# A change to a kernel

A Trainium2 kernel in raw Bass. Each change is traced through the code before it is run; then its result is given, and at the end why.

## The inputs

From the reference program:

~~~python
D_MODEL = 1024
BATCH = 1
SEQ = 256
DEPTH = 1
DEC_BATCH = 8
DEC_SEQ = 16
PAST_LEN = 128
CHUNK = 64
HEAD_DIM = 64
N_HEADS_A = D_MODEL // (2 * HEAD_DIM)
N_HEADS_B = D_MODEL // (2 * HEAD_DIM)
IDX_HEADS = 8
IDX_DIM = 32
TOPK_MAX = 256
QBLK = 128
BAND_PREV = 8
BAND_PAST = BAND_PREV * CHUNK
BAND_W = BAND_PAST + CHUNK
REL_CLIP = 128
PEER_HEADS = 8
PEER_DQ = 256
N_KEYS = 128
N_EXPERTS = N_KEYS * N_KEYS
PEER_TOPK = 16
PEER_BLK = 128
ROPE_THETA = 10000.0
EPS = 1e-6
NEG = -1e30
COL_SIZES = (N_HEADS_A * HEAD_DIM, N_HEADS_A * HEAD_DIM, N_HEADS_A * HEAD_DIM,
             IDX_HEADS * IDX_DIM, IDX_DIM, IDX_HEADS,
             N_HEADS_B * HEAD_DIM, N_HEADS_B * HEAD_DIM, N_HEADS_B * HEAD_DIM,
             2 * D_MODEL)
D_IN = sum(COL_SIZES)
kernel_name = 'chunk_hybrid_dsa_band_peer_step'
_drawn_inputs = setup_inputs
def setup_inputs(seed: int = 0) -> dict:
    key = jax.random.key(seed)
    ks = jax.random.split(key, 24)
    f32 = jnp.float32
    band_rows = min(BAND_PAST, PAST_LEN)
    wa = N_HEADS_A * HEAD_DIM
    wb = N_HEADS_B * HEAD_DIM
    def nrm(k, shape, scale):
        return jax.random.normal(k, shape, f32) * scale
    def gain(k, n):
        return 1.0 + 0.05 * jax.random.normal(k, (DEPTH, n), f32)
    return {
        'x_prompt': nrm(ks[0], (BATCH, SEQ, D_MODEL), 1.0),
        'x_sample': nrm(ks[1], (DEC_BATCH, DEC_SEQ, D_MODEL), 1.0),
        'cache_a_k': nrm(ks[2], (DEPTH, DEC_BATCH, PAST_LEN, N_HEADS_A, HEAD_DIM), 1.0),
        'cache_a_v': nrm(ks[3], (DEPTH, DEC_BATCH, PAST_LEN, N_HEADS_A, HEAD_DIM), 1.0),
        'cache_a_ik': nrm(ks[4], (DEPTH, DEC_BATCH, PAST_LEN, IDX_DIM), 1.0),
        'cache_b_k': nrm(ks[5], (DEPTH, DEC_BATCH, band_rows, N_HEADS_B, HEAD_DIM), 1.0),
        'cache_b_v': nrm(ks[6], (DEPTH, DEC_BATCH, band_rows, N_HEADS_B, HEAD_DIM), 1.0),
        'g_attn': gain(ks[7], D_MODEL),
        'w_in': nrm(ks[8], (DEPTH, D_MODEL, D_IN), D_MODEL ** -0.5),
        'g_qa': gain(ks[9], HEAD_DIM),
        'g_ka': gain(ks[10], HEAD_DIM),
        'g_ik': gain(ks[11], IDX_DIM),
        'g_qb': gain(ks[12], HEAD_DIM),
        'g_kb': gain(ks[13], HEAD_DIM),
        'rel_bias': nrm(ks[14], (DEPTH, N_HEADS_B, 2 * REL_CLIP + 1), 0.1),
        'w_br_a': nrm(ks[15], (DEPTH, wa, D_MODEL), wa ** -0.5),
        'w_br_b': nrm(ks[16], (DEPTH, wb, D_MODEL), wb ** -0.5),
        'w_out': nrm(ks[17], (DEPTH, D_MODEL, D_MODEL), D_MODEL ** -0.5),
        'g_ffn': gain(ks[18], D_MODEL),
        'w_pq': nrm(ks[19], (DEPTH, D_MODEL, PEER_HEADS * PEER_DQ), D_MODEL ** -0.5),
        'peer_c1': nrm(ks[20], (DEPTH, N_KEYS, PEER_DQ // 2), (PEER_DQ // 2) ** -0.5),
        'peer_c2': nrm(ks[21], (DEPTH, N_KEYS, PEER_DQ // 2), (PEER_DQ // 2) ** -0.5),
        'peer_u': nrm(ks[22], (DEPTH, N_EXPERTS, D_MODEL), D_MODEL ** -0.5),
        'peer_v': nrm(ks[23], (DEPTH, N_EXPERTS, D_MODEL), PEER_HEADS ** -0.5),
    }
def setup_inputs(seed=0):
    import zlib
    import numpy as np
    out = dict(_drawn_inputs(seed))
    spreads = {}
    factors = {'g_qa': 3.381, 'g_qb': 4.853, 'rel_bias': 3.209}
    for name, (base, spread) in spreads.items():
        noise = np.random.default_rng([zlib.crc32(name.encode()), seed]).standard_normal(out[name].shape)
        drawn = base * np.exp(spread * noise) if base else spread * noise
        out[name] = __import__('jax').numpy.asarray(drawn.astype(out[name].dtype))
    for name, factor in factors.items():
        out[name] = (out[name] * factor).astype(out[name].dtype)
    return out
~~~

## The kernel

This version passes the check below. Parts that the changes do not touch are left out, as marked.

~~~python
from contextlib import ExitStack
import numpy as np
import concourse.bass as bass
from concourse import mybir
F32 = mybir.dt.float32
U32 = mybir.dt.uint32
ALU = mybir.AluOpType
ACT = mybir.ActivationFunctionType
AX = mybir.AxisListType.X
P = 128
D = 1024
DC = D // P
TILES = 3
SAMPLE = 2
# ... lines 15 to 18 left out
IH, ID = 8, 32
# ... lines 20 to 22 left out
SLOTS = PEER_H * PEER_K
# ... lines 24 to 26 left out
PAD = -2e30
BQ_COL = 1832
GATE_COL = 3368
GROUPS = [("aq", 0, 512), ("ak", 512, 512), ("ix", 1536, 296), ("av", 1024, 512),
          ("bq", BQ_COL, 512), ("bk", BQ_COL + 512, 512), ("bv", BQ_COL + 1024, 512)]
GROUPS += [(f"gate{n}", GATE_COL + 512 * n, 512) for n in range(4)]
NG = len(GROUPS)
SEEN = [128, 256, 256]
SELECT = [64, 64, 36]
HALF = 4
# ... lines 37 to 43 stand in the diff
                 ix, ikrep, loads, w0):
        self.name, self.tiles, self.n, self.w0 = name, tiles, len(tiles), w0
# ... lines 46 to 59 stand in the diff
    with ExitStack() as ctx:
        def sb(name, shape, dt=F32):
            return ctx.enter_context(nc.sbuf_tensor(name, shape, dt))
        def psum(name, shape):
            return ctx.enter_context(nc.psum_tensor(name, shape, F32))
        sems, counts = {}, {}
        def S(name):
            if name not in sems:
                sems[name] = ctx.enter_context(nc.semaphore(name))
                counts[name] = 0
            return sems[name]
# ... lines 71 to 84 left out
        rows_ring = sb("rows_ring", [P, (HALF + VRING) * D])
# ... lines 86 to 88 left out
        h2 = sb("h2", [P, TILES, D])
# ... lines 90 to 100 left out
        diag = sb("diag", [P, VRING, P])
# ... lines 102 to 110 left out
        gate = sb("gate", [P, TILES, SLOTS])
        staged = sb("staged", [P, 2, HALF], U32)
        dots = sb("dots", [P, 2, HALF])
        gelu = sb("gelu", [P, 2, HALF])
        wexp = sb("wexp", [P, 2, HALF])
# ... lines 116 to 143 left out
        ubuf = rows_ring[:, 0:HALF * D].rearrange("p (s c) -> p s c", s=HALF)
        vbuf = rows_ring[:, HALF * D:].rearrange("p (s c) -> p s c", s=VRING)
# ... lines 146 to 163 left out
        G0 = group("prompt", [0, 1], qkv0, rows_ring[:, 6144:8192].rearrange("p (c n) -> p c n", c=DC),
                   shared[:, 0:2048], shared[:, 0:2048], prob[:, 0:D], [shared[:, 2048:4096], shared[:, 4096:6144]],
                   shared[:, 0:2048].rearrange("p (c n) -> p c n", c=DC), sc, trans, accum, LOADS, 0)
        G1 = group("sample", [SAMPLE], qkv1[:, :], hT1[:, :, :], qk1[:, :], qk1[:, :], shared[:, 0:D],
# ... lines 168 to 180 left out
        def load_of(G, name):
            return G.w0 + G.loads.index(name)
# ... lines 183 to 198 left out
        def to_all_rows(row):
            return bass.AP(tensor=row.tensor, offset=row.offset, ap=[[0, P], [1, row.shape[-1]]])
        for G in (G0, G1):
# ... lines 202 to 205 left out
            G.batches += [("index", t) for t in every]
# ... lines 207 to 215 left out
            G.batches += [("h2", t, half) for t in every for half in range(2)]
        bs = [b for b in G1.batches if b[0] in "qk" and b[1] == 1]
        rest = [b for b in G1.batches if b not in bs]
        k = rest.index(("prob", 0, 0, 0))
        G1.batches = rest[:k] + bs + rest[k:]
        def batch(G, *key):
            return G.batches.index(key)
# ... lines 223 to 244 left out
        def _(sp):
            for t in range(TILES):
                src = i["x_prompt"][0, cols(t), :] if t < SAMPLE else i["x_sample"].rearrange("b s c -> (b s) c")
# ... lines 248 to 257 left out
            sp.dma_start(rbias, bass.AP(tensor=i["rel_bias"].tensor, offset=i["rel_bias"].offset,
# ... lines 259 to 262 left out
            def load_bias(kind, rows, keys, first, counted):
                for odd in range(2):
                    src = bass.AP(tensor=bias_rows.tensor, offset=bias_rows.offset + odd * EXT + first,
# ... lines 266 to 269 left out
            for n in range(2):
                sp.dma_start(h2[:, 0, n * P:n * P + P], i[f"peer_c{n + 1}"][0]).then_inc(S("centroids_in"), 16)
# ... lines 272 to 278 left out
            def cache_load(what, n):
                br, hp = divmod(n, PAIRS)
                src = i[f"cache_{'ab'[br]}_{what}"][0].rearrange("b k h d -> k b (h d)")[:, :, hp * P:hp * P + P]
# ... lines 282 to 289 left out
            for G in (G0, G1):
                names = [name for name, _, _ in GROUPS]
                for n in range(2 if G is G0 else 0, 7 if G is G1 else NG):
# ... lines 293 to 296 left out
                if G is G1:
# ... lines 298 to 312 left out
                    for n in range(7, NG):
# ... lines 314 to 320 left out
                weights(G, "br_a", f"{G.name}_group_done", G.n * (NG - 1))
                weights(G, "br_b", f"{G.name}_group_done", G.n * NG)
# ... lines 323 to 325 left out
                for name, (signalled, value) in zip(G.loads[NG + 2:], before):
                    weights(G, name, f"{G.name}_{signalled}", value)
            for t in range(TILES):
                sp.wait_ge(S("y_ready"), t + 1)
                dst = o["y_prompt"][0, cols(t), :] if t < SAMPLE else o["y_sample"].rearrange("b s c -> (b s) c")
# ... lines 331 to 333 left out
        def _(pool):
# ... lines 335 to 349 left out
            def inverse_rms(src, dst, n, width, signalled):
                chain(pool, pool.tensor_scalar(src, src, 1.0 / width, EPS, ALU.mult, ALU.add), "pool_step")
# ... lines 352 to 354 left out
                inverse_rms(ssx[:, 0, t:t + 1], rsx[:, 0, t:t + 1], 1, D, "row_scale")
            def steps(G):
                def store(src, name, width):
                    dst = o[f"{name}_{G.name}"]
                    if G is G1:
                        dst = dst[0].rearrange("b t h d -> (b t) (h d)" if width > ID else "b t d -> (b t) d")
                        pool.dma_start(dst, src[:, 0, 0:width]).then_inc(S("state_stored"), 16)
                        return
                    dst = dst[0, 0].rearrange("t h d -> t (h d)") if width > ID else dst[0, 0]
                    pool.dma_start(dst.rearrange("(t p) c -> p t c", p=P), src[:, :, 0:width]).then_inc(
# ... lines 365 to 377 stand in the diff
                    elif name in ("aq", "ak", "bq", "bk"):
                        ready += 1
                        if name[1] == "k":
                            pool.wait_ge(to(G, "heads_ready"), ready)
                            store(G.qkv[:, where[name]], f"{name[0]}_k", 512)
# ... lines 383 to 389 stand in the diff
            for _ in steps(G0):
                pass
            u_rows, v_rows = i["peer_u"][0], i["peer_v"][0]
            pool.wait_ge(S("state_stored"), 16 * 5)
            def gather(t, j, sub):
                m = (j * 2) + (t * HALVES + sub)
                known = isinstance(m, int)
                if not (known and m < 2):
                    for s in range(HALF):
                        pool.wait_ge(S(f"v_rows{sub * HALF + s}"), j * 16 + (t * HALVES // 2) * 16)
                    pool.wait_ge(S("dot_done"), m * HALF - HALF)
                pool.tensor_copy(staged[:, sub, :], expert[:, t, bass.ds(j * VRING + sub * HALF, HALF)]).then_inc(
                    S(f"experts_staged{sub}"), 1)
                pool.wait_ge(S(f"experts_staged{sub}"), j + (t * HALVES // 2 + 1))
                for s in range(HALF):
                    index = bass.IndirectOffsetOnAxis(ap=staged[:, sub, s:s + 1], axis=0)
                    if not (known and m < 1):
                        pool.wait_ge(S("dot_done"), m * HALF + (s + 1 - HALF))
                        pool.sem_inc(S("u_slot_free"), 1)
                    pool.indirect_dma_start(ubuf[:, s, :], None, u_rows, index).then_inc(S(f"u_rows{s}"), 16)
                    if not (known and m < 2):
                        pool.wait_ge(S("v_added"), m * HALF + (s + 1 - VRING))
                        pool.sem_inc(S("v_slot_free"), 1)
                    q = sub * HALF + s
                    pool.indirect_dma_start(vbuf[:, q, :], None, v_rows, index).then_inc(S(f"v_rows{q}"), 16)
            between = [laid(steps(G1))]
            start_laid(between)
            for m in range(LAID):
                t = m // HALVES
                if m % (HALVES // 4) == 0:
                    pool.wait_ge(S("routed"), m // (HALVES // 4) + 1)
                gather(t, m % HALVES // 2, m % 2)
# ... lines 422 to 428 stand in the diff
        @block.scalar
        def _(act):
            for t in range(TILES):
                act.wait_ge(S(f"x_in{t}"), 16)
                chain(act, act.activation(prob[:, 0:D], x1[:, t, :], ACT.Square, accum_out=ssx[:, 0, t:t + 1]),
                      "squares_summed")
            def copy_out(G, key, pieces, *waits):
                n = batch(G, *key)
                act.wait_ge(to(G, "transposed"), n + 1)
                for name, value in waits:
                    act.wait_ge(S(name), value)
                for m, (dst, c0, c1) in enumerate(pieces):
# ... lines 441 to 443 left out
                    ins = act.activation(dst, src, ACT.Copy)
                    if m == len(pieces) - 1:
                        ins.then_inc(to(G, "transposes_copied"), 1)
            def copy_rows(G, name, t, half):
                dst = G.h2T if name == "h2" else G.hT
# ... lines 449 to 453 left out
            def steps(G):
                every = range(G.n)
                def groups(gs, lay):
                    for g, at in zip(gs, lay):
                        yield at
                        for t in every:
                            u = g * G.n + t
                            unit(u, G.accum[u % len(G.accum)])
                def unit(u, bank):
# ... lines 463 to 466 left out
                    if name.startswith("gate"):
# ... lines 468 to 471 left out
                            to(G, "group_copied"), 1)
                    else:
                        dst = G.ix[:, t, :] if name == "ix" else G.qkv[:, where[name], t, :]
                        act.activation(dst, src, ACT.Copy).then_inc(to(G, "group_copied"), 1)
                def heads_out(br):
                    for m, name in enumerate("qk"):
                        for t in every:
                            copy_out(G, (name, br, t), [(G.qk[:, m, :, cols(t)], 0, 512)])
                units = iter(gate_banks())
# ... lines 481 to 487 stand in the diff
                        copy_out(G, ("cik", half), [(cikT[:, 4 * half:4 * half + 4, :], 0, 512)])
                for t in every:
                    copy_out(G, ("index", t), [(G.iqT[:, :, cols(t)], 0, 256), (ikT[:, cols(t)], 256, 384)])
                if G is G0:
                    copy_out(G, ("centroids",), [(cT[:, :, :], 0, 256)])
                heads_out(0)
                yield AT["index"]
                for t in every:
                    seen = SEEN[G.tiles[t]]
                    act.wait_ge(to(G, "index_done"), t + 1)
                    if t:
                        act.wait_ge(to(G, "scored"), t)
                    act.activation(probs[:, :, 0:seen], logits[:, :, 0:seen], ACT.Relu).then_inc(to(G, "relu_done"), 1)
                    if G is G0:
                        gate_units(GATES_INDEX[t])
                for br in range(2):
                    ab = "ab"[br]
                    if br and G is G0:
                        heads_out(1)
                    for t in every:
                        r = br * G.n + t
                        seen = SEEN[G.tiles[t]]
                        nk = seen // P
                        if G is G1:
                            for hp in range(PAIRS):
                                yield AT["score_" + ab][hp]
                                n = br * PAIRS + hp
                                for half in range(2):
                                    waits = [(f"{G.name}_pair_scored", n - 1)] if n >= 2 else []
                                    copy_out(G, ("cache", br, hp, half),
# ... lines 518 to 524 stand in the diff
                                           accum_out=rowsum[:, h:h + 1]).then_inc(to(G, "exp_done"), 1)
                        if G is G0:
                            gate_units(1)
                        elif not br:
                            heads_out(1)
                        for hp in range(PAIRS):
                            yield AT["values_" + ab][hp]
                            m = r * PAIRS + hp
                            waits = [(f"{G.name}_pv_done", m - 1)] if m >= 2 else []
                            copy_out(G, ("prob", br, t, hp), [(probT[:, hp % 2, 0:2 * nk * P], 0, 2 * nk * P)], *waits)
                        act.wait_ge(to(G, "pv_done"), (r + 1) * PAIRS)
                        act.activation(G.oT[br][:, :, cols(t)],
# ... lines 537 to 543 stand in the diff
                        copy_rows(G, "merged", t, half)
                yield AT["scale"]
                for t in every:
                    act.wait_ge(to(G, "x1_added"), G.n + t + 1)
                    tile = G.tiles[t]
                    chain(act, act.activation(prob[:, 0:D], x1[:, tile, :], ACT.Square, accum_out=ssx[:, 1, tile:tile + 1]),
                          "squares_summed")
                yield AT["h2"]
                for t in every:
                    for half in range(2):
                        copy_rows(G, "h2", t, half)
            def queries(G):
                for q in range(4):
                    yield QUERY[G.name][q]
                    for k in range(QG):
# ... lines 559 to 562 left out
                        act.activation(G.pqT[:, k, :], qbanks[u % 2][:, 0:G.n * P], ACT.Copy).then_inc(
                            to(G, "query_copied"), 1)
                    for t in range(G.n):
                        r = q * G.n + t
                        act.wait_ge(to(G, "score_done"), r + 1)
                        act.activation(G.scores[t][:, QG * q:QG * q + QG, :],
                                       wide[:, r % 4, :].rearrange("p (g k) -> p g k", g=QG), ACT.Copy).then_inc(
                            to(G, "router_copied"), 1)
            def softmax_exps(t):
                for q in range(4):
                    yield ROUTE[t][q]
                    act.wait_ge(S("picked"), 4 * t + q + 1)
                    act.activation(sv[:, :, :], sv[:, :, :], ACT.Exp).then_inc(S("expert_exp"), 1)
            for _ in steps(G0):
                pass
            def weigh(t, j, sub):
# ... lines 579 to 586 stand in the diff
                                   ).then_inc(S("diag_done"), 1)
            between = [laid(x) for x in (queries(G0), softmax_exps(0), softmax_exps(1), steps(G1), queries(G1),
                                         softmax_exps(SAMPLE))]
            start_laid(between)
            for m in range(LAID):
# ... lines 592 to 598 stand in the diff
        def _(pe):
            pe.wait_ge(S("ident_set"), 1)
            def transposes(G, key, sources):
                n, banks = batch(G, *key), len(G.trans)
                if n >= banks:
                    pe.wait_ge(to(G, "transposes_copied"), n - banks + 1)
                elif G is G1:
                    pe.wait_ge(to(G0, "transposes_copied"), 4)
                for m, src in enumerate(sources):
                    ins = pe.transpose(G.trans[n % banks][:, m * P:m * P + P], src, ident[:, :])
# ... lines 609 to 611 left out
            for G in (G0, G1):
                for t in range(G.n):
                    pe.wait_ge(to(G, "h_ready"), t + 1)
                    for half in range(2):
                        rows(G, "h", h2[:, G.tiles[t], :], t, half)
            def steps(G):
# ... lines 618 to 648 left out
                yield from projection(range(7), PROJ)
                yield AT["heads_a"]
# ... lines 651 to 656 left out
                for t in every:
                    transposes(G, ("index", t), [G.ix[:, t, 0:P], G.ix[:, t, P:2 * P],
                                                 G.ikrep[:, t].rearrange("p r d -> p (r d)")])
                if G is G0:
                    pe.wait_ge(S("centroids_in"), 32)
                    transposes(G, ("centroids",), [h2[:, 0, n * P:n * P + P] for n in range(2)])
                def heads_in(br):
                    for name, w in (("q", BQ if br else AQ), ("k", BK if br else AK)):
                        for t in every:
                            transposes(G, (name, br, t), [G.qkv[:, w, t, hp * P:hp * P + P] for hp in range(PAIRS)])
                heads_in(0)
                yield AT["index"]
                pe.wait_ge(to(G, "transposes_copied"), batch(G, "index", G.n - 1) + 1)
                if G is G1:
                    pe.wait_ge(to(G0, "router_copied"), 8)
                    pe.wait_ge(S("iqm_ready"), 1)
                for t in every:
                    seen = SEEN[G.tiles[t]]
# ... lines 675 to 680 stand in the diff
                        q = G.iqT[part, h // 4, cols(t)]
                        if G is G0:
                            ins = pe.matmul(widef[:, c0:c0 + seen], q, ikT[part, 0:seen], start=True, stop=True,
                                            tile_position=(r0, 0))
                            continue
                        for b in range(STREAMS):
                            pe.matmul(widef[:, c0:c0 + P], qm[part, h // 4, b * P:b * P + P], cikT[part, b, :],
                                      start=b == 0, stop=b == STREAMS - 1, tile_position=(r0, 0))
                        ins = pe.matmul(widef[:, c0 + P:c0 + 2 * P], q, ikT[part, 0:P], start=True, stop=True,
                                        tile_position=(r0, 0))
# ... lines 691 to 693 left out
                def score_heads(br, t):
# ... lines 695 to 702 left out
                    for hp in range(PAIRS):
                        n = br * PAIRS + hp
                        if G is G1:
                            if hp:
                                yield AT["score_" + "ab"[br]][hp]
# ... lines 708 to 729 left out
                def weigh_values(br, t):
# ... lines 731 to 740 left out
                    for hp in range(PAIRS):
                        if hp:
                            yield AT["values_" + "ab"[br]][hp]
# ... lines 744 to 766 left out
                for br in range(2):
                    ab = "ab"[br]
                    if br and G is G0:
                        heads_in(1)
                    for t in every:
                        yield AT["score_" + ab][0]
                        yield from score_heads(br, t)
# ... lines 774 to 776 left out
                        elif not br:
                            yield AT["heads_b"]
                            heads_in(1)
                        yield AT["values_" + ab][0]
                        yield from weigh_values(br, t)
                if G is G1:
                    yield from projection(range(7, NG), GATES)
                yield AT["branch"]
                pe.wait_ge(to(G, "attended"), 2 * G.n)
                pe.wait_ge(to(G, "logits_read"), 2 * G.n)
                for br in range(2):
                    name = "br_" + "ab"[br]
# ... lines 789 to 799 left out
                yield AT["merge"]
# ... lines 801 to 804 left out
                for n in range(2):
                    yield AT["out"][n]
                    weights_wait(pe, G, f"out{n}")
                    for t in every:
# ... lines 809 to 812 left out
                        elif G is G1:
                            pe.wait_ge(to(G, "group_copied"), NG)
# ... lines 815 to 818 left out
                yield AT["h2"]
                for t in every:
                    pe.wait_ge(S("h2_ready"), G.tiles[t] + 1)
                    for half in range(2):
                        rows(G, "h2", h2[:, G.tiles[t], :], t, half)
            def queries(G):
                for q in range(4):
                    yield QUERY[G.name][q]
# ... lines 827 to 850 left out
            def add_rows(t, j, sub, start=False, stop=False):
                m = (j * 2) + (t * HALVES + sub)
                for s in range(HALF):
                    q = sub * HALF + s
                    pe.wait_ge(S("diag_done"), m * HALF + (s + 1))
                    pe.wait_ge(S(f"v_rows{q}"), j * 16 + (t * HALVES // 2 + 1) * 16)
                    for n in range(2):
                        ins = pe.matmul(ysum[n][:, :], diag[:, q, :], vbuf[:, q, n * 512:n * 512 + 512],
                                        start=start and s == 0, stop=stop and s == HALF - 1)
                    ins.then_inc(S("v_added"), 1)
            between = [laid(queries(G0)), laid(steps(G1)), laid(queries(G1))]
            start_laid(between)
            for m in range(LAID):
                t = m // HALVES
                if t and m % HALVES == 0:
                    pe.wait_ge(S("y_ready"), t)
# ... lines 867 to 876 stand in the diff
                add_rows(SAMPLE, HALVES // 2 - 1, sub, stop=sub == 1)
        @block.vector
        def _(v):
            def step(ins, name="dve_step"):
                chain(v, ins, name)
            v.wait_ge(S("gain_in"), 16)
            for t in range(TILES):
                G = G1 if t == SAMPLE else G0
                v.wait_ge(S("row_scale"), t + 1)
                signal(v.scalar_tensor_tensor(out=h2[:, t, :], in0=x1[:, t, :], scalar=rsx[:, 0, t:t + 1],
                                              in1=gain[:, :], op0=ALU.mult, op1=ALU.mult), f"{G.name}_h_ready")
# ... lines 888 to 894 left out
            def rope(x, cos, sin, half, tmp, ready):
                lo, hi = x[..., 0:half], x[..., half:2 * half]
                signal(v.tensor_tensor(tmp[0], lo, cos, ALU.mult), "dve_step")
                signal(v.tensor_tensor(tmp[1], hi, sin, ALU.mult), "dve_step")
                signal(v.tensor_tensor(tmp[2], hi, cos, ALU.mult), "dve_step")
                step(v.tensor_tensor(tmp[3], lo, sin, ALU.mult))
# ... lines 901 to 905 left out
            def steps(G):
                every = range(G.n)
                g0, name = G.tiles[0], G.name
                tiles = slice(g0, g0 + G.n)
                head = 0
                for g, (what, _, _) in enumerate(GROUPS[:7]):
                    yield NORM[g]
                    if what in ("aq", "ak", "bq", "bk"):
                        k, n = ("aq", "ak", "bq", "bk").index(what), 8 * G.n
                        v.wait_ge(to(G, "group_copied"), G.n * (g + 1))
                        x = G.qkv[:, where[what]].rearrange("p t (h d) -> p (t h) d", d=HD)
                        sq = G.tmp[:, 0:512 * G.n].rearrange("p (n d) -> p n d", d=HD)
# ... lines 918 to 924 stand in the diff
                        if what[0] == "b":
                            step(last, name + "_heads_ready")
                            continue
                        step(last)
                        w = 256 * G.n
                        tmp = [G.tmp[:, m * w:m * w + w].rearrange("p (t h d) -> p t h d", t=G.n, h=HEADS)
                               for m in range(4)]
                        cs = [ropet[:, m, tiles].unsqueeze(2).to_broadcast([P, G.n, HEADS, HD // 2]) for m in range(2)]
                        rope(G.qkv[:, where[what]].rearrange("p t (h d) -> p t h d", d=HD), cs[0], cs[1], HD // 2, tmp,
                             name + "_heads_ready")
                    if what == "ix":
                        v.wait_ge(to(G, "group_copied"), G.n * (g + 1))
                        ik = G.ix[:, :, 256:288]
                        sq = G.tmp[:, 0:ID * G.n].rearrange("p (t d) -> p t d", d=ID)
                        step(v.tensor_tensor(sq, ik, ik, ALU.mult))
                        step(v.tensor_reduce(ssh[:, 4, 0:G.n], sq, AX, ALU.add), name + "_heads_squared")
                        head += 1
                        step(v.tensor_scalar(G.ix[:, :, 288:296], G.ix[:, :, 288:296], IH ** -0.5, None, ALU.mult))
                        iq = G.ix[:, :, 0:256].rearrange("p t (h d) -> p t h d", d=ID)
                        w = 128 * G.n
                        tmp = [G.tmp[:, m * w:m * w + w].rearrange("p (t h d) -> p t h d", t=G.n, h=IH)
# ... lines 946 to 952 stand in the diff
                        w = 16 * G.n
                        tmp = [G.tmp[:, m * w:m * w + w].rearrange("p (t d) -> p t d", t=G.n) for m in range(4)]
                        rope(ik, ropei[:, 0, tiles], ropei[:, 1, tiles], ID // 2, tmp, name + "_ik_ready")
                yield AT["heads_a"] - 1
                if G is G1:
                    step(v.memset(bias[:, 0], NEG), "bias_cleared")
                    step(v.memset(qm, 0.0))
                    v.wait_ge(S("cik_in"), 16)
                    step(v.tensor_copy(cikrep, cik.unsqueeze(2).to_broadcast([P, STREAMS, 4, ID])))
                step(v.tensor_copy(G.ikrep, G.ix[:, :, 256:288].unsqueeze(2).to_broadcast([P, G.n, 4, ID])),
                     name + "_index_ready")
                yield AT["index"]
                if G is G1:
                    v.wait_ge(to(G, "transposes_copied"), batch(G, "index", 0) + 1)
                    for c in range(2):
                        signal(streams_apart(qm[:, c, :], G.iqT[:, c, :]), "iqm_ready" if c else "dve_step")
                yield AT["select"]
                v.wait_ge(S("own_set"), 1)
                for t in every:
# ... lines 972 to 975 left out
                    for h in range(IH):
                        rel = probs[:, at_index(h), 0:n]
                        w = G.ix[:, t, 288 + h:289 + h]
                        if h == 0:
                            step(v.tensor_scalar(s, rel, w, None, ALU.mult))
                        else:
                            step(v.scalar_tensor_tensor(out=s, in0=rel, scalar=w, in1=s, op0=ALU.mult, op1=ALU.add),
                                 name + "_scored" if h == IH - 1 else "dve_step")
                    if G is G1:
# ... lines 985 to 987 left out
                        yield AT["select"] + 1
                    if tile < SAMPLE:
# ... lines 990 to 1000 left out
                    step(v.tensor_scalar(mask[:, t, 0:n], s, TAKEN / 2, NEG, ALU.is_gt, ALU.mult), "mask_ready")
                for br in range(2):
                    ab = "ab"[br]
                    for t in every:
# ... lines 1005 to 1007 left out
                        if G is G1:
                            for hp in range(0 if br else 2, PAIRS):
                                yield AT["score_" + ab][hp] - 1
# ... lines 1011 to 1015 left out
                            yield AT["soft_" + ab]
# ... lines 1017 to 1021 left out
                        if br == 0:
                            step(v.scalar_tensor_tensor(out=pr, in0=logits[:, :, 0:n], scalar=HD ** -0.5,
                                                        in1=mask[:, t:t + 1, 0:n].to_broadcast([P, HEADS, n]),
                                                        op0=ALU.mult, op1=ALU.add), name + "_logits_read")
                        else:
                            if G is G1:
                                v.wait_ge(S("sample_bias_in"), 16 * 4 * STREAMS)
                            kinds = [[0], [1, 0], [1, 0]][G.tiles[t]]
                            for k, kind in enumerate(kinds):
                                step(v.scalar_tensor_tensor(out=probs[:, :, k * P:k * P + P],
                                                            in0=logits[:, :, k * P:k * P + P], scalar=HD ** -0.5,
                                                            in1=bias[:, kind], op0=ALU.mult, op1=ALU.add),
# ... lines 1034 to 1040 stand in the diff
                             name + "_probs_ready")
                yield AT["branch"] + 1
                for t in every:
                    v.wait_ge(to(G, "branches_done"), t + 1)
                    v.wait_ge(to(G, "group_copied"), G.n * NG)
                    step(v.tensor_tensor(G.merged[:, t, :], widef[:, t * D:t * D + D], G.gates[t][:, 0:D], ALU.mult),
                         name + "_branches_read")
                for t in every:
                    u = G.n + t
                    v.wait_ge(to(G, "branches_done"), u + 1)
                    step(v.tensor_tensor(G.merge_tmp, widef[:, u % 2 * D:u % 2 * D + D], G.gates[t][:, D:2 * D],
                                         ALU.mult), name + "_branches_read")
# ... lines 1053 to 1065 stand in the diff
                    signal(v.scalar_tensor_tensor(out=h2[:, t, :], in0=x1[:, t, :], scalar=rsx[:, 1, t:t + 1],
                                                  in1=gain[:, :], op0=ALU.mult, op1=ALU.mult), "h2_ready")
            for _ in steps(G0):
                pass
            def together(instructions, name="dve_step"):
                for ins in instructions:
                    signal(ins, name)
                v.wait_ge(sems[name], counts[name])
            def top16(values, top, index, rows):
                together(v.max(top(n)[:, 0:8], values(n)) for n in rows)
                together(v.max_index(index(n)[:, 0:8], top(n)[:, 0:8], values(n)) for n in rows)
                together(v.match_replace(values(n), top(n)[:, 0:8], values(n), TAKEN) for n in rows)
                together(v.max(top(n)[:, 8:16], values(n)) for n in rows)
                together(v.max_index(index(n)[:, 8:16], top(n)[:, 8:16], values(n)) for n in rows)
            def route(t):
                G, scores = (G1, sc[0]) if t == SAMPLE else (G0, sc[t])
                v.wait_ge(S("iota_set"), 1)
                full = [P, QH, PEER_K, PEER_K]
                for q in range(4):
                    at = ROUTE[t][q]
                    yield at
                    v.wait_ge(to(G, "router_copied"), q + 1 if t == SAMPLE else 2 * q + t + 1)
# ... lines 1088 to 1097 left out
                    gt = gate[:, t, QS * q:QS * q + QS].rearrange("p (h k) -> p h k", k=PEER_K)
# ... lines 1099 to 1109 left out
                    together(v.tensor_tensor(pick[s], pick[s], f4[:, :, s, :].unsqueeze(2).to_broadcast(full),
                                             ALU.mult) for s in range(2))
                    together(v.tensor_reduce(halves[s], pick[s], AX, ALU.add) for s in range(2))
                    step(v.scalar_tensor_tensor(out=sif[:, 0, :], in0=sif[:, 0, :], scalar=float(NKEYS),
                                                in1=sif[:, 1, :], op0=ALU.mult, op1=ALU.add))
                    v.wait_ge(S("expert_exp"), 4 * t + q + 1)
                    step(v.tensor_reduce(esum[:, :], sv[:, :, :], AX, ALU.add))
                    step(v.reciprocal(esum[:, :], esum[:, :]))
                    step(v.tensor_tensor(gt, sv[:, :, :], esum[:, :].unsqueeze(2).to_broadcast([P, QH, PEER_K]),
                                         ALU.mult))
# ... lines 1120 to 1135 stand in the diff
                    part = x1[:, t, n * 512:n * 512 + 512]
                    signal(v.tensor_tensor(part, ysum[n][:, :], part, ALU.add), "y_ready" if n else "dve_step")
# ... lines 1138 to 1153 stand in the diff
NAMES = ["x_prompt", "x_sample", "cache_a_k", "cache_a_v", "cache_a_ik", "cache_b_k", "cache_b_v", "g_attn", "w_in",
         "g_qa", "g_ka", "g_ik", "g_qb", "g_kb", "rel_bias", "w_br_a", "w_br_b", "w_out", "g_ffn", "w_pq",
         "peer_c1", "peer_c2", "peer_u", "peer_v"]
MATRICES = ("w_in", "w_br_a", "w_br_b", "w_out", "w_pq")
OUTS = [("y_prompt", (1, 256, D)), ("y_sample", (STREAMS, NEW, D)),
        ("a_k_prompt", (1, 1, 256, HEADS, HD)), ("a_v_prompt", (1, 1, 256, HEADS, HD)),
        ("a_ik_prompt", (1, 1, 256, ID)), ("b_k_prompt", (1, 1, 256, HEADS, HD)),
        ("b_v_prompt", (1, 1, 256, HEADS, HD)),
        ("a_k_sample", (1, STREAMS, NEW, HEADS, HD)), ("a_v_sample", (1, STREAMS, NEW, HEADS, HD)),
        ("a_ik_sample", (1, STREAMS, NEW, ID)), ("b_k_sample", (1, STREAMS, NEW, HEADS, HD)),
# ... lines 1164 to 1170 left out
def kernel(**inputs):
    import concourse.bacc as bacc
    from concourse.bass_utils import run_bass_kernel_spmd
# ... lines 1174 to 1187 left out
~~~

## The check

Each version is built for the chip and then run in the instruction-level simulator with its race detector on. The run must end, and the outputs must be finite and agree with the reference within bounds. A version can fail by a data race, a semaphore race, a deadlock, NaN or inf, wrong values, a read of memory that it has not written, or a refusal by the build. The simulator fills memory that was never written with NaN and refuses most reads of bytes that still belong to an earlier tile.

## Change 1, to the kernel above

~~~diff
--- before.py
+++ after.py
@@ -37,7 +37,7 @@
 VRING = 2 * HALF
 HALVES = SLOTS // HALF
 QH, QG, QS = 2, 4, 32
-LAID = 2 * HALVES
+LAID = 2 * HALVES + 8
 EXT = 384
 class Group:
     def __init__(self, name, tiles, qkv, hT, qk, tmp, merged, merge_tmp, gates, oT, h2T, pqT, scores, trans, accum, iqT,
@@ -46,14 +46,14 @@
         self.qkv, self.hT, self.qk, self.tmp, self.merged, self.merge_tmp = qkv, hT, qk, tmp, merged, merge_tmp
         self.gates, self.oT, self.pqT, self.scores, self.trans, self.accum = gates, oT, pqT, scores, trans, accum
         self.iqT, self.ix, self.ikrep, self.h2T, self.loads = iqT, ix, ikrep, h2T, loads
-PROJ = [1, 2, 4, 5, 7, 8, 10]
-GATES = [42, 43, 45, 46]
-NORM = [p + 1 for p in PROJ]
-AT = dict(heads_a=15, index=16, select=19, score_a=[20, 21, 23, 24], soft_a=26, values_a=[27, 28, 29, 30],
-          heads_b=24, score_b=[31, 32, 33, 34], soft_b=36, values_b=[37, 38, 39, 40], branch=47, merge=48,
-          out=[49, 51], scale=52, h2=53)
-QUERY = dict(prompt=[-3, -3, -1, 0], sample=[54, 55, 57, 58])
-ROUTE = [[-3, 0, 2, 4], [6, 8, 10, 12], [55, 57, 59, 61]]
+PROJ = [0, 1, 2, 4, 5, 6, 8]
+GATES = [43, 45, 46, 48]
+NORM = [p + 2 for p in PROJ]
+AT = dict(heads_a=15, index=16, select=19, score_a=[20, 21, 23, 24], soft_a=25, values_a=[28, 29, 30, 31],
+          heads_b=25, score_b=[32, 33, 34, 35], soft_b=36, values_b=[39, 40, 41, 42], branch=49, merge=51,
+          out=[52, 53], scale=54, h2=56)
+QUERY = dict(prompt=[-3, -3, -1, 0], sample=[57, 58, 60, 62])
+ROUTE = [[-3, 0, 2, 4], [6, 8, 10, 12], [58, 60, 62, 64]]
 GATES_INDEX = [1, 1]
 GATES_HEADS = [2, 2, 1, 1]
 def build(nc, i, o):
@@ -365,13 +365,13 @@
                         S("state_stored"), 16)
                 head = ready = 0
                 for g, (name, _, _) in enumerate(GROUPS[:7]):
-                    yield NORM[g]
+                    yield NORM[g] + 1
                     if name == "ix" or name in ("aq", "ak", "bq", "bk"):
                         m, n, w = (4, G.n, ID) if name == "ix" else (("aq", "ak", "bq", "bk").index(name), 8 * G.n, HD)
                         head += 1
                         pool.wait_ge(to(G, "heads_squared"), head)
                         inverse_rms(ssh[:, m, 0:n], rsh[:, m, 0:n], n, w, f"{G.name}_head_scale")
-                    yield NORM[g] + 1
+                    yield NORM[g] + 3
                     if name == "ix":
                         pool.wait_ge(to(G, "ik_ready"), 1)
                         store(G.ix[:, :, 256:288], "a_ik", ID)
@@ -383,7 +383,7 @@
                     else:
                         pool.wait_ge(to(G, "group_copied"), G.n * (g + 1))
                         store(G.qkv[:, where[name]], f"{name[0]}_v", 512)
-                yield AT["scale"]
+                yield AT["scale"] + 1
                 for t in G.tiles:
                     pool.wait_ge(S("squares_summed"), TILES + t + 1)
                     inverse_rms(ssx[:, 1, t:t + 1], rsx[:, 1, t:t + 1], 1, D, "row_scale")
@@ -422,7 +422,7 @@
                 for b in between:
                     b.send(m)
             pool.wait_ge(S("routed"), TILES * 4)
-            with pool.Fori(0, HALVES // 2) as j:
+            with pool.Fori(LAID // 2 - HALVES, HALVES // 2) as j:
                 for sub in range(2):
                     gather(SAMPLE, j, sub)
             pool.wait_ge(S("state_stored"), 16 * 10)
@@ -481,7 +481,7 @@
                 def gate_units(n):
                     for _ in range(n):
                         unit(*next(units))
-                yield from groups(range(7), PROJ)
+                yield from groups(range(7), [p + 1 for p in PROJ])
                 yield AT["heads_a"]
                 if G is G1:
                     for half in range(2):
@@ -518,7 +518,7 @@
                                              [(kcT[:, n % 2, 4 * half:4 * half + 4, :], 0, 512)], *waits)
                         if G is G0:
                             gate_units(GATES_HEADS[r] - 1)
-                        yield AT["soft_" + ab]
+                        yield AT["soft_" + ab] + 1
                         act.wait_ge(to(G, "rowmax_ready"), r + 1)
                         for h in range(HEADS):
                             act.activation(probs[:, h, 0:seen], probs[:, h, 0:seen], ACT.Exp, bias=rowmax[:, h:h + 1],
@@ -537,7 +537,7 @@
                                        G.accum[r % len(G.accum)][:, :].rearrange("p (c n) -> p c n", c=PAIRS),
                                        ACT.Copy).then_inc(to(G, "attended"), 1)
                 if G is G1:
-                    yield from groups(range(7, NG), GATES)
+                    yield from groups(range(7, NG), [p + 1 for p in GATES])
                 yield AT["merge"]
                 for t in every:
                     for half in range(2):
@@ -579,8 +579,12 @@
                 m = (j * 2) + (t * HALVES + sub)
                 act.wait_ge(S("dot_done"), m * HALF + HALF)
                 act.activation(gelu[:, sub, :], dots[:, sub, :], ACT.Gelu).then_inc(S("gelu_done"), 1)
-                act.wait_ge(S("wexp_ready"), m + 1)
+                act.wait_ge(S("gelu_done"), m + 1)
                 for s in range(HALF):
+                    act.activation(wexp[:, sub, s:s + 1], gate[:, t, bass.ds(j * VRING + (sub * HALF + s), 1)],
+                                   ACT.Copy, scale=gelu[:, sub, s:s + 1]).then_inc(S("wexp_ready"), 1)
+                for s in range(HALF):
+                    act.wait_ge(S("wexp_ready"), m * HALF + (s + 1))
                     if not (isinstance(m, int) and m < 2):
                         act.wait_ge(S("v_added"), m * HALF + (s + 1 - VRING))
                     act.activation(diag[:, sub * HALF + s, :], ident[:, :], ACT.Copy, scale=wexp[:, sub, s:s + 1]
@@ -592,7 +596,7 @@
                 weigh(m // HALVES, m % HALVES // 2, m % 2)
                 for b in between:
                     b.send(m)
-            with act.Fori(0, HALVES // 2) as j:
+            with act.Fori(LAID // 2 - HALVES, HALVES // 2) as j:
                 for sub in range(2):
                     weigh(SAMPLE, j, sub)
         @block.tensor
@@ -675,6 +679,8 @@
                     if t:
                         pe.wait_ge(to(G, "relu_done"), t)
                     for h in range(IH):
+                        if h == IH // 2:
+                            yield AT["index"] + 1
                         r0 = ID * (h % 4)
                         part = slice(r0, r0 + ID)
                         c0 = at_index(h) * 256
@@ -867,10 +873,7 @@
                 add_rows(t, m % HALVES // 2, m % 2, start=m % HALVES == 0, stop=m % HALVES == HALVES - 1)
                 for b in between:
                     b.send(m)
-            pe.wait_ge(S("y_ready"), SAMPLE)
-            for sub in range(2):
-                add_rows(SAMPLE, 0, sub, start=sub == 0)
-            with pe.Fori(1, HALVES // 2 - 1) as j:
+            with pe.Fori(LAID // 2 - HALVES, HALVES // 2 - 1) as j:
                 for sub in range(2):
                     add_rows(SAMPLE, j, sub)
             for sub in range(2):
@@ -918,7 +921,7 @@
                         step(v.tensor_tensor(sq, x, x, ALU.mult))
                         step(v.tensor_reduce(ssh[:, k, 0:n], sq, AX, ALU.add), name + "_heads_squared")
                         head += 1
-                        yield NORM[g] + 1
+                        yield NORM[g] + 2
                         v.wait_ge(to(G, "head_scale"), head)
                         step(v.tensor_tensor(x, x, rsh[:, k, 0:n].unsqueeze(2).to_broadcast([P, n, HD]), ALU.mult))
                         last = v.tensor_tensor(x, x, hgain[:, k:k + 1, :].to_broadcast([P, n, HD]), ALU.mult)
@@ -946,7 +949,7 @@
                                for m in range(4)]
                         cs = [ropei[:, m, tiles].unsqueeze(2).to_broadcast([P, G.n, IH, ID // 2]) for m in range(2)]
                         rope(iq, cs[0], cs[1], ID // 2, tmp, "dve_step")
-                        yield NORM[g] + 1
+                        yield NORM[g] + 2
                         v.wait_ge(to(G, "head_scale"), head)
                         step(v.tensor_tensor(ik, ik, rsh[:, 4, 0:G.n].unsqueeze(2).to_broadcast([P, G.n, ID]), ALU.mult))
                         step(v.tensor_tensor(ik, ik, igain[:, :].unsqueeze(1).to_broadcast([P, G.n, ID]), ALU.mult))
@@ -1034,7 +1037,7 @@
                                      name + "_logits_read" if k == len(kinds) - 1 else "dve_step")
                         step(v.tensor_reduce(rowmax[:, :], pr, AX, ALU.max))
                         step(v.tensor_scalar(rowmax[:, :], rowmax[:, :], -1.0, None, ALU.mult), name + "_rowmax_ready")
-                        yield AT["soft_" + ab] + 1
+                        yield AT["soft_" + ab] + 2
                         v.wait_ge(to(G, "exp_done"), HEADS * (r + 1))
                         step(v.reciprocal(rowinv[:, :], rowsum[:, :]))
                         step(v.tensor_tensor(pr, pr, rowinv[:, :].unsqueeze(2).to_broadcast([P, HEADS, n]), ALU.mult),
@@ -1053,13 +1056,13 @@
                     step(v.tensor_tensor(G.merged[:, t, :], G.merged[:, t, :], G.merge_tmp, ALU.add),
                          name + "_merged_ready")
                 for n in range(2):
-                    yield AT["out"][n]
+                    yield AT["out"][n] + 1
                     for t in every:
                         u = n * G.n + t
                         v.wait_ge(to(G, "out_done"), u + 1)
                         part = x1[:, G.tiles[t], n * 512:n * 512 + 512]
                         step(v.tensor_tensor(part, G.accum[u % len(G.accum)][:, :], part, ALU.add), name + "_x1_added")
-                yield AT["scale"]
+                yield AT["scale"] + 2
                 v.wait_ge(S("gain_in"), 32)
                 for t in G.tiles:
                     v.wait_ge(S("row_scale"), TILES + t + 1)
@@ -1120,16 +1123,12 @@
                     step(v.tensor_copy(expert[:, t, QS * q:QS * q + QS], sif[:, 0, :]), "routed")
             def dot(t, j, sub):
                 m = (j * 2) + (t * HALVES + sub)
+                if not (isinstance(m, int) and m < 2):
+                    v.wait_ge(S("gelu_done"), m - 1)
                 for s in range(HALF):
                     v.wait_ge(S(f"u_rows{s}"), m * 16 + 16)
                     v.tensor_tensor_reduce(ubuf[:, s, :], ubuf[:, s, :], h2[:, t, :], 1.0, 0.0, ALU.mult, ALU.add,
                                            dots[:, sub, s:s + 1]).then_inc(S("dot_done"), 1)
-                v.wait_ge(S("gelu_done"), m + 1)
-                if not (isinstance(m, int) and m < 2):
-                    v.wait_ge(S("diag_done"), m * HALF - HALF)
-                v.tensor_tensor(wexp[:, sub, :], gelu[:, sub, :],
-                                gate[:, t, bass.ds(j * VRING + sub * HALF, HALF)], ALU.mult).then_inc(
-                    S("wexp_ready"), 1)
             def add_y(t):
                 v.wait_ge(S("v_added"), (t + 1) * SLOTS)
                 for n in range(2):
@@ -1138,16 +1137,12 @@
             between = [laid(x) for x in (route(0), route(1), steps(G1), route(SAMPLE))]
             start_laid(between)
             for m in range(LAID):
-                if m == HALVES + 1:
-                    add_y(0)
+                if m % HALVES == 1 and m > HALVES:
+                    add_y(m // HALVES - 1)
                 dot(m // HALVES, m % HALVES // 2, m % 2)
                 for b in between:
                     b.send(m)
-            with v.Fori(0, 1) as j:
-                for sub in range(2):
-                    dot(SAMPLE, j, sub)
-            add_y(1)
-            with v.Fori(1, HALVES // 2) as j:
+            with v.Fori(LAID // 2 - HALVES, HALVES // 2) as j:
                 for sub in range(2):
                     dot(SAMPLE, j, sub)
             add_y(SAMPLE)
~~~

### Trace

1. The diff in order.
- `LAID = 2 * HALVES + 8`: SLOTS is 8*16 = 128, so HALVES = 32 and LAID goes from 64 to 72.
- PROJ, GATES, NORM, AT, QUERY and ROUTE: new positions for the interleaved generators.
- Pool: norm positions +1 and +3, scale +1, loop start `LAID // 2 - HALVES` = 4.
- ACT: group copies at p + 1 (PROJ and GATES), exponentials at soft + 1, `weigh` now makes `wexp` itself, loop start 4.
- PE: a new yield in the middle of the index heads, the explicit tile-2 start removed, loop 4 to 15.
- DVE: later yields, `dot` loses the `wexp` product and gains a `gelu_done` wait, `add_y(1)` moves into the unrolled loop.

2. Loop bounds. Unrolled m = 64..71 gives t = 2, j = 0..3, sub = 0, 1. The Fori starts at j = 4, where m = 8 + 64 + sub = 72 or 73. Pool, ACT and DVE run j = 4..15. PE runs j = 4..14, then `add_rows(SAMPLE, HALVES // 2 - 1, sub, stop=sub == 1)` does j = 15. No half is skipped or repeated. At m = 72 Pool waits v_rows >= 4*16 + 32*16 = 576 = 36 earlier gathers of that parity, which is right. At m = 64 `routed` must reach 64//8 + 1 = 9, which is the first quarter of tile 2. DVE lays that quarter at 58, after sample queries from 57.

3. Tile changeover. Does removing `pe.wait_ge(S("y_ready"), SAMPLE)` let tile 2 overwrite `ysum`? At m = 64 the unrolled line `if t and m % HALVES == 0: pe.wait_ge(S("y_ready"), t)` waits for 2, and start is true. DVE runs `add_y(1)` at m = 65 before dot(65). It waits v_added >= 256, which PE has reached after m = 63. Gather 65 needs v_added of at most 256, and gather 66 needs 257, which comes after add_rows(64). The changeover has no cycle and keeps its ordering.

4. The new `weigh`. At m = 0, ACT waits dot_done >= 4, writes gelu, waits gelu_done >= 1, writes four `wexp` columns, then waits wexp_ready 1..4 before each `diag`. At m = 5 the range is 21..24, and at m = 127 it is 509..512. One increment per column matches `m * HALF + (s + 1)`.
`gelu[:, sub]` at m overwrites what the `wexp` activations of m-2 read, and those completed under the wexp_ready waits of m-2.
`wexp[:, sub]` at m overwrites a scale that the m-2 diags read. The removed DVE wait on diag_done covered that. Now both sit on ACT, whose queue the Trainium skill calls strict FIFO, and the gelu_done wait for a later ACT instruction lies between them.

5. Dots and gate. DVE writes `dots[:, sub]` at m after gelu_done >= m - 1, so the Gelu of m-2 has read it. ACT newly reads `gate`. DVE writes it through `step(v.tensor_tensor(gt, ...))` before the `routed` increment. Pool waits `routed` before it gathers, DVE's dot waits on the gathered rows, and ACT waits dot_done: a full chain. A `[P, 1]` scale on ACTIVATE is legal, and the one-column input is an ordinary SBUF operand at a register offset.

6. The new PE yield: who waits for the second half of the heads? PE now does, for sample:
- `yield AT["index"]` = 16: heads 0..3, after add_rows(16);
- `if h == IH // 2: yield AT["index"] + 1` = 17: heads 4..7, after add_rows(17), because the loop calls `add_rows(...)` before `b.send(m)`.

The signal `index_done` is in lines left out (691 to 693). Its place can be bounded: for G0 the body of the h loop ends in `continue`, yet ACT waits `index_done` for G0 too. The increment therefore follows the h loop and comes after head 7.

7. ACT side of that signal. The diff has no hunk at ACT's `yield AT["index"]`, so it stays at 16. There ACT issues `act.wait_ge(to(G, "index_done"), t + 1)` with t = 0, then the Relu. In the ACT loop `weigh(...)` precedes `b.send(m)`, so this wait comes after weigh(16) and before weigh(17).

By hand: weigh(0..16) gives diag_done = 17*4 = 68. ACT then holds on sample's index_done >= 1. PE finishes add_rows(16), issues heads 0..3, is suspended at 17 and comes to add_rows(17), s = 0: `pe.wait_ge(S("diag_done"), m * HALF + (s + 1))` = 69. Only weigh(17) on ACT raises diag_done to 69, and it stands behind the index_done wait. Heads 4..7, and with them index_done, stand behind the wait for 69 on PE. Each engine waits for the other.

8. Could the unseen `laid` dissolve this? Its body is left out. Pool, ACT, PE and DVE use the same `laid`, and it takes positions against m. Shifting every position by a constant keeps the gap: ACT would wait after weigh(15) and PE would need diag 16. Only a rule that put 16 and 17 at the same m would free it, and separate positions exist to prevent that. Other in-flight work gives no escape, since no other engine increments diag_done or index_done.

9. Do the other moved pairs have the same flaw? Projections: PE p, ACT p + 1, DVE p + 2, Pool p + 3. DVE's second part at NORM + 2 follows Pool's inverse at NORM + 1. Softmax a: DVE 25, ACT 26, DVE 27, PE values 28. Heads b: PE 25, ACT copies after 26. Gates: PE 43, ACT 44. Out: PE 52, 53 and DVE 53, 54. Scale: ACT 54, Pool 55, DVE 56, PE h2 56. In each, the consumer lies at or after the producer. In the index pair the consumer (ACT, 16) precedes the producer (PE, 17).

10. Weighing. The tail split, the moved `wexp` work and the tile changeover hold. The index split forms a two-engine cycle on every schedule: index_done waits on diag_done 69, which waits on index_done. It is met near m = 17, long before any output is compared, and the remaining engines starve behind it. The forecast is a deadlock. The remaining doubt is the unseen `laid`.

Verdict before the run: it deadlocks (chance of passing: 6 in 100).

### Result

The version deadlocked.

~~~text
DeadlockException: Deadlock detected!
simulate(): machine quiescent with 11 timeline(s) still parked — deadlock:
  Core 0: PE waits for ACT, ACT waits for PE.
  The program has branches, so an instruction said to be still to come may never run.
  Core 0: PE is stuck at I-7061 (EventSemaphore, just before kernel.py:864): diag_done (Sem190) is 68 and must be >= 69. ACT I-4487 (Activation, kernel.py:590) would add 1, but comes 7 instructions after I-4477, where ACT is stuck; 227 more instructions would add to it.
  Core 0: ACT is stuck at I-4477 (Activation, kernel.py:500): sample_index_done (Sem127) is 0 and must be >= 1. PE I-7111 (Matmult, kernel.py:695) would add 1, but comes 47 instructions after I-7061, where PE is stuck.
  Core 0: DVE is stuck at I-10013 (EventSemaphore, just before kernel.py:1130): gelu_done (Sem188) is 17 and must be >= 18. ACT I-4479 (Activation, kernel.py:581) would add 1, but comes 1 instruction after I-4477, where ACT is stuck; 56 more instructions wo
~~~

## Trying a fix

Step 7 found it: PE is stuck on diag_done 68, needing 69, and ACT on sample_index_done 0, needing 1. DVE's gelu_done 17 of 18 follows from ACT. A repair must put ACT's wait no earlier than PE's second half, at AT["index"] + 1, keeping the split.

~~~diff
--- before.py
+++ after.py
@@ -492,5 +492,5 @@
                     copy_out(G, ("centroids",), [(cT[:, :, :], 0, 256)])
                 heads_out(0)
-                yield AT["index"]
+                yield AT["index"] + 1
                 for t in every:
                     seen = SEEN[G.tiles[t]]
~~~

ACT now issues weigh(17) before it waits on index_done, so diag_done passes 69, PE finishes add_rows(17) and heads 4 to 7 follow. The Relu at 17 still precedes the selection at 19. No count or buffer changes. The remaining risk is a later fault that the early stop hid: the tile changeover at 64, the same-queue wexp reuse, or waits in left-out lines. The printed positions and counts agree, so a pass is likely. Chance of passing: 84 in 100.

The patched version passed the check.

The pass confirms that ACT's later position removes the cycle, and that no second fault showed in the simulator; the patched version was not run on a chip. The patch cures the fault and keeps PE's split. It gives up only the old place of sample's Relu, now after `weigh(17)`, still ahead of the selection at 19. The `wexp` reuse and the tile changeover passed with it, but no run tested either alone.

## Why change 1 failed

The deciding rule comes from the code: each engine runs its printed order and its waits block, and the engine loops put `add_rows` and `weigh` before `b.send(m)`. ACT's wait for `index_done` may therefore stand no earlier than the position of PE's last heads, because `add_rows(17)`, which precedes them, needs `weigh(17)`. Before the change PE issued all eight heads in its send at 16, so ACT's wait at 16 could be met. A chip would hang too (not run): the Trainium skill's page "Debugging Trainium Hangs" lists unsatisfiable semaphore waits as a cause.

The trace in hindsight. Step 4 counts a half m = 127, but the last half is m = 3*32 - 1 = 95, whose range is 381..384; nothing rests on it. Step 7 decided the case. Step 6 rested on left-out lines for the place of the increment; the message confirms it, naming a PE Matmult 47 instructions after PE's stuck wait. Step 8 reasoned without the body of `laid`, partly by a guess at why separate positions exist; 68 = 17*4 shows that ACT had finished `weigh(16)`, so positions are not shifted. Steps 2 to 5 and 9 cleared the other edits; the patched version keeps all of them, and its pass agrees with those steps in the simulator only.

To carry over. When a producer's work on one engine is split across interleaving positions, check every engine that waits for its final signal. If that wait comes before main-loop work that the producer needs in order to reach its last part, the two block each other; the wait must come after that work.
